# A change to a kernel

A Trainium2 kernel in raw Bass. Each change is traced through the code before it is run; then its result is given, and at the end why.

## The inputs

From the reference program:

~~~python
D_MODEL = 2048
BATCH = 1
SEQ = 256
DEPTH = 1
DEC_BATCH = 8
DEC_SEQ = 8
PAST_LEN = 2048
PAGE_SIZE = 128
MIX_WIDTH = D_MODEL
POOL_WIDTH = MIX_WIDTH // 2
POOL_WINDOWS = (2, 4, 8, 16)
POOL_GROUP = POOL_WIDTH // len(POOL_WINDOWS)
POOL_BUF = max(POOL_WINDOWS) - 1
RWKV_WIDTH = MIX_WIDTH - POOL_WIDTH
HEAD_DIM = 64
N_HEADS = RWKV_WIDTH // HEAD_DIM
DECAY_LORA = 64
AAA_LORA = 64
GATE_LORA = 160
SHIFT_WIDTH = 3 * RWKV_WIDTH + DECAY_LORA + AAA_LORA + GATE_LORA
PROJ_WIDTH = POOL_WIDTH + SHIFT_WIDTH
LNX_EPS = 64e-5
RMS_EPS = 1e-6
N_EXPERTS = 16
N_EXPERT_GROUPS = 4
EXPERTS_PER_GROUP = N_EXPERTS // N_EXPERT_GROUPS
TOP_K = 2
GROUP_SCORE_K = 2
D_EXPERT = D_MODEL // 2
MOE_BLOCK = 128
kernel_name = "hybrid_pool_rwkv7_moe_adaln_step"
~~~

The reference program's inputs, by name, type and shape:

~~~text
x_prompt: float32 [1, 256, 2048]
x_sample: float32 [8, 8, 2048]
state_wkv: float32 [1, 8, 16, 64, 64]
state_pool: float32 [1, 8, 15, 1024]
state_shift: float32 [1, 8, 3360]
c_prompt: float32 [1, 2048]
c_sample: float32 [8, 2048]
w_ada: float32 [1, 2048, 12288]
b_ada: float32 [1, 12288]
norm1_g: float32 [1, 2048]
norm2_g: float32 [1, 2048]
w_in: float32 [1, 2048, 4384]
w_pool: float32 [1, 4, 256, 256]
pool_scale: float32 [1, 1024]
mu_shift: float32 [1, 3360]
w0: float32 [1, 1024]
w2: float32 [1, 64, 1024]
a0: float32 [1, 1024]
a2: float32 [1, 64, 1024]
g2: float32 [1, 160, 1024]
k_k: float32 [1, 1024]
k_a: float32 [1, 1024]
r_k: float32 [1, 1024]
lnx_w: float32 [1, 1024]
lnx_b: float32 [1, 1024]
w_out: float32 [1, 2048, 2048]
w_router: float32 [2048, 16]
b_router: float32 [16]
w_gate: float32 [1, 16, 2048, 1024]
w_up: float32 [1, 16, 2048, 1024]
w_down: float32 [1, 16, 1024, 2048]
final_g: float32 [2048]
~~~

## The kernel

This version passes the check below. Parts that the changes do not touch are left out, as marked.

~~~python
from contextlib import ExitStack
import concourse.bass as bass
from concourse import mybir
from concourse.alu_op_type import AluOpType as ALU
ACT = mybir.ActivationFunctionType
AX = mybir.AxisListType
F32 = mybir.dt.float32
I32 = mybir.dt.int32
U32 = mybir.dt.uint32
P = 128
D = 2048
KT = D // P
# ... lines 13 to 24 left out
C = 64
# ... lines 26 to 30 left out
NE, NG, EPG = 16, 4, 4
FE = 1024
FT = FE // P
UNIT = 4096
SLOT = 64
MAXB = NE + (2 * T - 1) // SLOT
# ... lines 37 to 43 left out
def at(first, n=1):
    return slice(first, first + n) if isinstance(first, int) else bass.ds(first, n)
def earlier(eng, sem, turns, each=1):
    if not isinstance(turns, int) or turns > 0:
        eng.wait_ge(sem, turns * each)
class Order:
    def __init__(self, eng, sem, base=0):
        self.eng, self.sem, self.base, self.n = eng, sem, base, 0
    def did(self, ins):
        self.n += 1
        ins.then_inc(self.sem, 1)
        return ins
    def settle(self):
        self.eng.wait_ge(self.sem, self.base + self.n)
# ... lines 58 to 70 left out
def build(nc, A, O):
    ctx = ExitStack()
    with ctx:
        def sb(name, shape, dt=F32, scope=None):
            return (scope or ctx).enter_context(nc.sbuf_tensor(name, shape, dt))
        own = {}
        def sem(name, scope=None):
            handle = (scope or ctx).enter_context(nc.semaphore(name))
            own.setdefault(id(scope), []).append(handle)
            return handle
        PS = ctx.enter_context(nc.psum_tensor("PS", [P, 8, 512], F32))
# ... lines 82 to 110 left out
        ld_w = [sem(f"ld_w{j}") for j in range(4)]
        ld_wide = [sem(f"ld_wide{j}") for j in range(3)]
        s_wo = [sem(f"s_wo{j}") for j in range(4)]
        w_out = A["w_out"][0].rearrange("(k p) n -> p k n", p=P)
        wx = ring[:, 0:2 * P * KT].rearrange("p (j k n) -> p j k n", j=2, k=KT)
        s_wx = [sem(f"s_wx{j}") for j in range(2)]
        x_early = ring[:, 2 * P * KT:2 * P * KT + 3 * T].rearrange("p (k t) -> p k t", k=3)
        s_xe = sem("s_xe")
        zrow = silT[:, :, :].rearrange("p k n -> p (k n)")[:, 0:27 * NC9].rearrange("p (j c) -> p j c", j=27)
        shift_out = sem("shift_out")
        past_pe, past_ve, past_pool = (sem(n) for n in "past_pe past_ve past_pool".split())
        phase_a(nc, A, O, sb, sem, prep, locals())
# ... lines 123 to 125 left out
        phase_b(nc, A, O, sb, sem, heads, locals())
        clear(nc, own[id(heads)])
        heads.close()
        phase_mix(nc, A, O, sb, sem, locals())
def phase_a(nc, A, O, sb, sem, sc, G):
    PS, ident, eps, PT, bT, adaT, silT = (G[k] for k in "PS ident eps PT bT adaT silT".split())
# ... lines 132 to 135 left out
    with ExitStack() as es:
# ... lines 137 to 148 left out
        t_raw, raw_ev, raw_out = (sem(n, sc) for n in "t_raw raw_ev raw_out".split())
        ld_x = [sem(f"ld_x{i}", sc) for i in range(3)]
        ld_c, ld_s, ld_p, ld_b, ld_pool = (sem(n, sc) for n in "ld_c ld_s ld_p ld_b ld_pool".split())
        ld_a = [sem(f"ld_a{j}", sc) for j in range(3)]
        hlo_ok, w1_done = (sem(n, sc) for n in "hlo_ok w1_done".split())
        id_ready, prow_zero, cs_ready = (sem(n, sc) for n in "id_ready prow_zero cs_ready".split())
        t_par, t_c, t_s, t_pool, t_x, x_evac, ada_mm, ada_used = (
            sem(n, sc) for n in "t_par t_c t_s t_pool t_x x_evac ada_mm ada_used".split())
        ada_copied, ada_red, par_ev, c_ev, sq_done, sqrt_done, xs_done, gp_seq, ve_seq, sil_a, x_evac2 = (
            sem(n, sc) for n in "ada_copied ada_red par_ev c_ev sq_done sqrt_done xs_done gp_seq ve_seq sil_a x_evac2".split())
        block = es.enter_context(nc.Block())
        @block.sync
        def _(sp):
            sp.dma_start(crow[0:1, :], A["c_prompt"]).then_inc(ld_c, 16)
            sp.dma_start(crow[1:NC9, :], A["c_sample"]).then_inc(ld_c, 16)
            def unit(n):
                c0 = GROUPS[n // 4] * P
                if n >= 3:
                    sp.wait_ge(ada_used, n - 2)
                sp.dma_start(part[n % 3], w_ada4[n % 4, :, :, c0:c0 + 1024]).then_inc(ld_a[n % 3], 16)
# ... lines 169 to 189 left out
        def _(act):
# ... lines 191 to 205 left out
            for i, (t0, n) in enumerate(TILES):
                nc.scalar.activation(ss2[0:n, i:i + 1], ss[0:n, i:i + 1], ACT.Sqrt, bias=eps[0:n, 0:1],
                                     scale=1.0 / D).then_inc(sqrt_done, 1)
            for k in range(0, KT, 2):
                act.wait_ge(t_x, k + 1)
                nc.scalar.copy(hT[:, k, :], PS[:, 4 + k % 4, 0:T]).then_inc(x_evac, 1)
# ... lines 212 to 230 left out
        def _(pe):
# ... lines 232 to 246 left out
            def unit(n):
                if n % 4 == 0 and n:
                    pe.wait_ge(ada_copied, n // 4)
                pe.wait_ge(ld_a[n % 3], 16 * (n // 3) + 16)
                for k in range(4):
                    kt = 4 * (n % 4) + k
                    for c in range(2):
                        g = 2 * c + k % 2
                        m = nc.tensor.matmul(PS[32 * g:32 * g + 32, 0, :], silT[:, kt, :],
                                             part[n % 3][:, k, 512 * c:512 * c + 512], start=(kt < 2),
                                             stop=(kt >= KT - 2), skip_group_check=True)
                m.then_inc(ada_used, 1)
# ... lines 259 to 399 left out
def modulate(nc, ve, o, hT, gs, sh, here=None, done=None, ks=range(0, KT, 4)):
# ... lines 401 to 422 left out
def phase_b(nc, A, O, sb, sem, sc, G):
    PS, ident, eps, PT, bT, adaT, silT, catT = (G[k] for k in "PS ident eps PT bT adaT silT catT".split())
# ... lines 425 to 430 left out
    with ExitStack() as es:
        t = lambda name, shape, dt=F32: sb(name, shape, dt, scope=sc)
        s = lambda names: [sem(n, None if n in ("ld_lora", "ld_sraw", "out_w", "out_p", "out_l", "out_m") else sc)
# ... lines 434 to 476 left out
        ld_a2 = [ld_a2, sem("ld_a3", sc)]
# ... lines 478 to 497 left out
        def states_out(eng, i, landed, rows=(0, 1)):
# ... lines 499 to 512 left out
        def masks(ve, o):
            ve.wait_ge(k_iota, 6)
            tt, ts = nc.vector.tensor_tensor, nc.vector.tensor_scalar
# ... lines 516 to 673 left out
        def _(pe):
# ... lines 675 to 683 left out
            def mixed(j, k, i, whole):
# ... lines 685 to 689 left out
                for r in (slice(0, P),) if whole else half:
                    nc.tensor.matmul(PS[r, j, 0:T], G["wo"][:, j, k, r], catT[:, k, :], start=(k == 0), stop=False,
                                     skip_group_check=True)
# ... lines 693 to 758 left out
            def pair(i, last):
# ... lines 760 to 767 left out
                def summed(bank, ones_, right):
                    for r in half:
                        m = nc.tensor.matmul(W[bank][r, 0:T], ones_[:, r], right[:, :], start=True, stop=True,
                                             skip_group_check=True)
# ... lines 772 to 814 left out
                def each(bank, left, right, start, stop, chunks=NCH):
                    for c in range(chunks):
                        for h, r in enumerate(half):
                            m = nc.tensor.matmul(W[bank][r, c * C:(c + 1) * C], left(c, h), right(c, h),
                                                 start=(start and c == 0), stop=(stop and c == chunks - 1),
                                                 skip_group_check=True)
# ... lines 821 to 849 left out
                for h, r in enumerate(half):
                    m = nc.tensor.matmul(W[2][r, 4 * C:5 * C], sgy[:, 1, :], ident[:, r], start=False, stop=False,
                                         skip_group_check=True)
                m.then_inc(t_g, 1)
                for h, r in enumerate(half):
                    nc.tensor.matmul(W[3][r, 4 * C:5 * C], ident[:, r], sgy[:, 0, :], start=True, stop=False,
                                     skip_group_check=True)
                ada(i, 1, 1)
                pe.wait_ge(bd_ok, 6 * i + 6)
                for c in range(4):
# ... lines 860 to 882 left out
                    for h, r in enumerate(half):
                        m = nc.tensor.matmul(W[1][r, 0:C], bkt[:, c, r], uv[:, c, r], start=True, stop=True,
                                             skip_group_check=True)
# ... lines 886 to 922 left out
            for k in range(KT - 1):
                nc.tensor.matmul(PS[:, 3, 0:T], G["wo"][:, 3, k, :], catT[:, k, :], start=(k == 0), stop=False,
                                 skip_group_check=True)
# ... lines 926 to 928 left out
        def _(act):
            act.wait_ge(k_zero, 1)
            for q in range(8):
# ... lines 932 to 943 left out
                nc.scalar.copy(plast[:, q % 2, :], bank[:, T - P:T]).then_inc(pool_in, 1)
                act.wait_ge(pool_in, q + 1)
                act.sem_inc(pre_ev, 1)
                if q == 5:
                    act.wait_ge(t_pt, 4)
                    nc.scalar.copy(ptok[:, :], PS[:, 3, :]).then_inc(ptok_ev, 1)
# ... lines 950 to 954 left out
            nc.scalar.copy(ptok[:, :], PS[:, 3, :]).then_inc(ptok_ev, 1)
# ... lines 956 to 961 left out
            def pair(i, last):
# ... lines 963 to 983 left out
                nc.scalar.copy(gg[:, :], W[3][:, 0:T]).then_inc(lev, 1)
# ... lines 985 to 1001 left out
                nc.scalar.copy(asum[:, :], PS[:, 3, :]).then_inc(a_cp, 1)
                act.wait_ge(t_tok, i + 1)
                nc.scalar.copy(bkt[:, :, :].rearrange("p c j -> p (c j)"), span(2, 5 * P)).then_inc(tok_ev, 1)
# ... lines 1005 to 1010 left out
                nc.scalar.copy(sgy[:, :, :].rearrange("p x t -> p (x t)"), W[3][:, 0:P]).then_inc(sg_ev, 1)
                for c in range(4):
                    now = slice(0, 5, 4) if c == 0 else slice(c, c + 1)
                    act.wait_ge(t_g, 4 * i + c + 1)
                    nc.scalar.copy(gs_[:, now, :], cut(W[2][:, 0:T])[:, now, :]).then_inc(g_ev, 1)
                    act.wait_ge(t_u, 4 * i + c + 1)
                    nc.scalar.copy(uv[half[1], now, half[1]], cut(W[0][:, 0:T])[half[1], now, :]).then_inc(u_ev2, 1)
                    if c == 1:
                        act.wait_ge(a_half, 4 * i + 4)
                        act.wait_ge(a_turn, 2 * i + 1)
                        nc.scalar.copy(asum[:, :], PS[:, 3, :]).then_inc(a_cp, 1)
                act.wait_ge(t_y, i + 1)
                nc.scalar.copy(yw[:, :], W[3][:, 0:T]).then_inc(yt_ev, 1)
# ... lines 1024 to 1029 left out
                nc.scalar.copy(pout[:, :], W[2][0:C, 0:P]).then_inc(so_ev, 1)
                nc.scalar.copy(sout[:, :, :].rearrange("p b j -> p (b j)"), W[1]).then_inc(so_ev, 1)
# ... lines 1032 to 1041 left out
        def _(ve):
# ... lines 1043 to 1086 left out
            def first(i, o):
# ... lines 1088 to 1090 left out
            first(0, o)
            o.settle()
            base = o.n
            def pair(i, last):
# ... lines 1095 to 1174 left out
                for n in range(1, LEVELS + 1):
# ... lines 1176 to 1186 left out
                    elif n == 3:
# ... lines 1188 to 1191 left out
                        if not last:
                            first(i + 1, o)
                nc.vector.scalar_tensor_tensor(out=rk[:, :], in0=zr[:, :], scalar=pc[:, K_RK:K_RK + 1], in1=k2[:, :],
                                               op0=ALU.mult, op1=ALU.mult).then_inc(rk_ok, 1)
                for c in range(4):
# ... lines 1197 to 1200 left out
                    end = lam[:, C * c + C - 1:C * c + C]
                    if c == 0:
                        nc.vector.tensor_scalar(st[:, :], W[1][:, 0:C], end, None, ALU.mult).then_inc(st_ok, 1)
                    else:
                        nc.vector.scalar_tensor_tensor(out=st[:, :], in0=W[1][:, 0:C], scalar=end, in1=stl[:, :],
# ... lines 1206 to 1248 left out
            with ve.Fori(1, PAIRS - 1) as i:
                pair(i, False)
            pair(PAIRS - 1, True)
def phase_mix(nc, A, O, sb, sem, G):
    PS, ident, eps, PT, adaT, catT, ring, wo, w_out, s_wo, past_pe, past_pool, ld_w = (
        G[k] for k in "PS ident eps PT adaT catT ring wo w_out s_wo past_pe past_pool ld_w".split())
    x2 = sb("x2", [P, 3, D])
    h2 = sb("h2", [P, 3, D])
# ... lines 1257 to 1259 left out
    nine = slice(C, C + NC9)
    gtr = x2[nine, 2, :]
    xt_dram, gate_dram, x_early, s_xe = (G[k] for k in "xt_dram gate_dram x_early s_xe".split())
    chosen, scores, sel, wts, dest = (sb(n, [P, 3, NE]) for n in "chosen scores sel wts dest".split())
# ... lines 1264 to 1270 stand in the diff
    token9 = sb("token9", [P, 3, NC9])
    ss4 = sb("ss4", [P, 3, 4])
    ssq = sb("ssq", [P, 8])
    cat = catT[:, :, :].rearrange("p k t -> p (k t)")
    gtm = cat[:, 0:2 * D].rearrange("p (v n) -> p v n", v=2)
    (s_x, s_br, s_rt, o_own, p_own, u_wo, gated, x2t_ok, ht_ok, t_back, xr_ev, sq_t, acc_ok, t_ss, ss_ok,
     sd_ok, t_rt, rt_ev, t_sb, sb_ev, t_sr, sr_ev, t_lg, lg_ok, sc_ok, t_hb, hb_ev, ch_ok, t_pos, k_own, a_own,
     s_fg, s_fin, y_out, t_gt, s_ev, gt_ev, rz, t_sh, sh_ev, t_pb, pb_ev, g_out, s_gt, be_ok) = (
        sem("m_" + n) for n in ("s_x s_br s_rt o_own p_own u_wo gated x2t_ok ht_ok t_back xr_ev sq_t acc_ok t_ss "
                                "ss_ok sd_ok t_rt rt_ev t_sb sb_ev t_sr sr_ev t_lg lg_ok sc_ok t_hb hb_ev ch_ok t_pos "
                                "k_own a_own s_fg s_fin y_out t_gt s_ev gt_ev rz t_sh sh_ev t_pb pb_ev g_out s_gt be_ok").split())
    (pick_ok, t_pk, xs_ev, t_xt, xt_ev, act_ev, up_ev, t_at, at_ev, dn_ev, pw_ok, t_pw, pw_ev, t_sc, sc_ev,
     x_ok, p2, w_own, sq_ok, f_own, fin_own, yg_ok, xd_ok, xs0_ev, xt0_ev) = (
# ... lines 1284 to 1289 stand in the diff
    w_down = A["w_down"][0].rearrange("e (q p k) n -> e q p (k n)", q=4, p=P)
    def load_unit(eng, e, u):
        src = (w_gate, w_up)[u % 2][at(e), u // 2] if u < 8 else w_down[at(e), u - 8]
        eng.dma_start(ring[:, (u % 6) * UNIT:(u % 6 + 1) * UNIT], src.rearrange("e p n -> p (e n)")).then_inc(ld_e[u % 6], 16)
    shrow = ring[0:NC9, 3 * UNIT:3 * UNIT + 27 * P]
    def unit(u, n):
        return ring[:, (u % 6) * UNIT:(u % 6 + 1) * UNIT].rearrange("p (k n) -> p k n", n=n)
    def gather(pe, b, rows9=None):
        pe.wait_ge(pick_ok, b + 1)
        for i, (t0, n) in enumerate(TILES):
            m = nc.tensor.matmul(PS[nine, 7, 0:SLOT], token9[0:n, i, :], pick[0:n, i, :], start=(i == 0), stop=(i == 2))
        m.then_inc(t_pb, 1)
        for i in range(3):
            if i == 2:
                pe.wait_ge(pb_ev, b + 1)
                if rows9 is not None:
                    pe.wait_ge(rows9, 4)
            for c in range(4):
                m = nc.tensor.matmul(PS[C * (c % 2):C * (c % 2) + C, 4 + c // 2, :], pick[:, i, :], hrow[:, c, i, :],
                                     start=(i == 0), stop=(i == 2), skip_group_check=True)
        m.then_inc(t_pk, 1)
    def picked_shift(ve, b):
        ve.wait_ge(t_pb, b + 1)
        nc.vector.tensor_copy(pick[nine, 2, :], PS[nine, 7, 0:SLOT]).then_inc(pb_ev, 1)
    def picks(ve, b):
        earlier(ve, t_pk, b)
        for i in range(3):
            ts_ = nc.vector.tensor_scalar(pick2[:, i, :], slotf[:, :], d01[:, 0, i:i + 1], None, ALU.is_equal)
        ts_.then_inc(p2, 1)
        ve.wait_ge(p2, 2 * b + 1)
        for i, (t0, n) in enumerate(TILES):
            m = nc.vector.scalar_tensor_tensor(out=pick[0:n, i, :], in0=slotf[0:n, :], scalar=d01[0:n, 1, i:i + 1],
                                               in1=pick2[0:n, i, :], op0=ALU.is_equal, op1=ALU.add)
        m.then_inc(pick_ok, 1)
        ve.wait_ge(pick_ok, b + 1)
        nc.vector.tensor_scalar(slotf[:, :], slotf[:, :], float(SLOT), None, ALU.add).then_inc(p2, 1)
        ve.wait_ge(p2, 2 * b + 2)
# ... lines 1327 to 1335 left out
    sum4 = mt("sum4", [P, NE])
    pairT = cat[:, 2 * D:2 * D + KT * (32 + NC9)].rearrange("p (k c) -> p k c", k=KT)
    sb4, srt = mt("sb4", [P, NE]), mt("srt", [P, 3, NE])
# ... lines 1339 to 1344 left out
    lower, first, steps = mt("lower", [P, EPG, EPG]), mt("first", [P, NG]), mt("steps", [P, T // SLOT])
    count = mt("count", [P, NE])
    flat = over[:, :, :, :].rearrange("p a e j -> p (a e j)")
    full = flat[:, 0:NE * (T // SLOT)].rearrange("p (e k) -> p e k", e=NE)
    near, far = (flat[:, n:n + 3 * NE].rearrange("p (i e) -> p i e", i=3) for n in (96, 144))
    small = mt("small", [P, 16, 3])
    nb = mt("nb", [P, 4, NE])
    browt = mt("browt", [P, NE])
    be = sqb[0:1, :, :].rearrange("p j t -> p (j t)")[:, 0:32 * NE].rearrange("p (b e) -> p b e", b=32)
# ... lines 1354 to 1359 left out
    logit = mt("logit", [P, 3, NE])
# ... lines 1361 to 1363 left out
    def mix_sync(sp):
        sp.dma_start(mg[:, 3:KT, :], xt_dram[:, 3 * T:KT * T].rearrange("p (k t) -> p k t", t=T)).then_inc(s_x, 16)
        sp.wait_ge(rz, 1)
        sp.dma_start(wrt[:, :, 0:NE], A["w_router"].rearrange("(k p) e -> p k e", p=P)).then_inc(s_rt, 16)
        sp.dma_start(browt[:, :], A["b_router"].partition_broadcast(P)).then_inc(s_br, 16)
        for n in range(6, KT):
# ... lines 1370 to 1378 left out
            elif n in (10, 11, 13):
                if n == 11:
                    sp.wait_ge(u_wo, 6)
                elif n == 13:
# ... lines 1383 to 1387 left out
    def mix_gpsimd(pool):
# ... lines 1389 to 1398 left out
        own(nc.gpsimd.memset(hflat[:, 960 + KT * T:3 * D], 0.0))
# ... lines 1400 to 1425 left out
        for g in range(NG):
            own(nc.gpsimd.memset(first[:, g:g + 1], float(NG - g)))
# ... lines 1428 to 1438 left out
    def mix_tensor(pe):
        def product(g, j):
# ... lines 1441 to 1450 left out
            if n < 4:
                for h in range(2):
                    r = slice(64 * h, 64 * h + 64)
                    m = nc.tensor.matmul(PS[r, j, 0:T], w[:, KT - 1, r], catT[:, KT - 1, :], start=False,
                                         stop=True, skip_group_check=True)
# ... lines 1456 to 1461 left out
        def router(g, tiles=range(4)):
            pe.wait_ge(ht_ok, 4 * g + tiles[-1] + 1)
            for j in tiles:
                m = nc.tensor.matmul(PS[32 * j:32 * j + 32, 7, 0:T], wrt[:, 4 * g + j, :], hT[:, 4 * g + j, :],
                                     start=(g == 0), stop=(4 * g + j >= KT - 5), skip_group_check=True)
            if g == 3:
                m.then_inc(t_rt, 1)
        def shifts(first, last):
            for j in range(first, last):
# ... lines 1471 to 1557 left out
        nc.tensor.matmul(PS[:, 1, 112:160], ones[:, :], picked, start=True, stop=True, skip_group_check=True
# ... lines 1559 to 1568 left out
        gather(pe, 0, s_ev)
    def mix_scalar(act):
        nc.scalar.activation(ssq[:, 3:4], eps[:, 0:1], ACT.Sqrt)
        for h, (first, last) in enumerate(((0, 16), (16, 27))):
            act.wait_ge(t_sh, h + 1)
            nc.scalar.copy(shrow[:, first * P:last * P], PS[0:NC9, 4:8, :].rearrange("p c n -> p (c n)")
                           [:, 0:(last - first) * P]).then_inc(sh_ev, 1)
# ... lines 1576 to 1582 left out
        def rows(g):
            act.wait_ge(t_back, g + 1)
            for i, (t0, n) in enumerate(TILES):
                nc.scalar.copy(x2[0:n, i, 512 * g:512 * g + 512], PS[0:n, 4 + i, :]).then_inc(xr_ev, 1)
# ... lines 1587 to 1589 left out
        nc.scalar.copy(sb4[:, :], PS[:, 7, 320:336]).then_inc(sb_ev, 1)
        act.wait_ge(t_sr, 1)
        nc.scalar.copy(srt[:, :, :].rearrange("p i e -> p (i e)"), PS[:, 7, 336:384]).then_inc(sr_ev, 1)
# ... lines 1593 to 1600 left out
        nc.scalar.copy(rlg[0:96, 0:T], PS[0:96, 7, 0:T])
        nc.scalar.copy(rlg[96:P, 0:T], PS[96:P, 7, 0:T]).then_inc(rt_ev, 1)
        square(15)
        act.wait_ge(t_ss, 1)
        nc.scalar.activation(ssq[:, 4:7], PS[:, 4:7, 0:1].rearrange("p i o -> p (i o)"), ACT.Sqrt, bias=eps[:, 0:1], scale=1.0 / D
                             ).then_inc(ss_ok, 1)
        nc.scalar.activation(ssq[:, 7:8], eps[:, 0:1], ACT.Sigmoid)
        act.wait_ge(lg_ok, 1)
        nc.scalar.activation(scores[:, :, :], logit[:, :, :], ACT.Sigmoid).then_inc(sc_ok, 1)
        for q, (is_h, i, c) in enumerate(ROWS):
            n = TILES[i][1]
            act.wait_ge(t_hb, 3 * (q // 3) + 3)
            if is_h:
                m = nc.scalar.activation(hrow[0:n, c, i, :], PS[0:n, HB[q % 6], :], ACT.Copy, scale=ssq[0:n, 4 + i:5 + i])
            else:
                m = nc.scalar.copy(x2[0:n, i, 512 * c:512 * c + 512], PS[0:n, HB[q % 6], :])
            m.then_inc(hb_ev, 1)
        for c in range(4):
            act.wait_ge(t_gt, c + 1)
            nc.scalar.copy(hrow[nine, c, 2, :], PS[0:NC9, SB[c], :]).then_inc(s_ev, 1)
        for c in range(4):
            nc.scalar.copy(gtr[:, 512 * c:512 * c + 512], PS[32:32 + NC9, SB[c], :]).then_inc(gt_ev, 1)
    def mix_vector(ve):
        o = Order(ve, o_own)
        tt, ts = nc.vector.tensor_tensor, nc.vector.tensor_scalar
# ... lines 1626 to 1628 left out
        step(ts(gs2[:, :, :], adaT[:, SC_M:SC_M + KT, :], 1.0, None, ALU.add))
        step(tt(gs2[:, :, :], gs2[:, :, :], PT[:, R_G2:R_G2 + KT].unsqueeze(2).broadcast_to([P, KT, NC9]), ALU.mult))
        o.did(nc.vector.tensor_reduce(sum4[:, :], ident[:, :].rearrange("p (g e) -> p e g", g=4)[:, 0:NE, :], AX.X,
# ... lines 1632 to 1635 left out
        for n in range(KT):
# ... lines 1637 to 1649 left out
            o.did(ts(hT[:, n, 0:NP_TOK], out[:, 0:NP_TOK], gs2[:, n, 0:1], None, ALU.mult))
# ... lines 1651 to 1653 left out
        step(nc.vector.reciprocal(ssq[:, 4:7], ssq[:, 4:7]))
        ve.wait_ge(t_lg, 1)
        ve.wait_ge(sr_ev, 1)
        step(tt(logit[:, :, :], PS[:, 0:3, 0:NE],
                ssq[:, 4:7].unsqueeze(2).broadcast_to([P, 3, NE]), ALU.mult))
# ... lines 1659 to 1662 left out
        step(tt(sel[:, :, :], scores[:, :, :], browt[:, :].unsqueeze(1).broadcast_to([P, 3, NE]), ALU.add))
# ... lines 1664 to 1690 left out
        step(tt(eq, eq, first[:, :].unsqueeze(1).broadcast_to([P, 3, NG]), ALU.mult))
# ... lines 1692 to 1702 left out
        step(ts(small[:, 2, :], small[:, 2, :], 1e-37, None, ALU.max))
        step(nc.vector.reciprocal(small[:, 2, :], small[:, 2, :]))
        step(tt(wts[:, :, :], wts[:, :, :], small[:, 2, :].unsqueeze(2).broadcast_to([P, 3, NE]), ALU.mult))
        ve.wait_ge(t_pos, 1)
        step(nc.vector.tensor_reduce(count[:, :], PS[:, 1, 112:160].rearrange("p (i e) -> p e i", i=3), AX.X, ALU.add))
        step(tt(full[:, :, :], count[:, :].unsqueeze(2).broadcast_to([P, NE, T // SLOT]),
                steps[:, :].unsqueeze(1).broadcast_to([P, NE, T // SLOT]), ALU.is_gt))
# ... lines 1710 to 1712 left out
        step(ts(nb[:, 2, :], nb[:, 2, :], float(SLOT), None, ALU.mult))
        step(tt(dest[:, :, :], PS[:, 1, 64:112].rearrange("p (i e) -> p i e", e=NE),
                nb[:, 2, :].unsqueeze(1).broadcast_to([P, 3, NE]), ALU.add))
        big = 8192.0
        o.did(nc.vector.scalar_tensor_tensor(out=near[:, :, :], in0=dest[:, :, :], scalar=-big, in1=chosen[:, :, :],
                                             op0=ALU.add, op1=ALU.mult))
        o.did(nc.vector.scalar_tensor_tensor(out=far[:, :, :], in0=dest[:, :, :], scalar=1.0, in1=chosen[:, :, :],
                                             op0=ALU.add, op1=ALU.mult))
# ... lines 1721 to 1724 left out
        o.did(ts(d01[:, 0, :], d01[:, 0, :], big, None, ALU.add))
        o.did(ts(d01[:, 1, :], d01[:, 1, :], -1.0, None, ALU.add))
        o.settle()
        picks(ve, 0)
        picked_shift(ve, 0)
        o.did(tt(be[:, :, :], nb[0:1, 1, :].unsqueeze(1).broadcast_to([1, 32, NE]),
                 bnum[:, :].unsqueeze(2).broadcast_to([1, 32, NE]), ALU.is_le))
        o.did(tt(odd[:, :], bnum[:, 0:32:2], nb[0:1, 1, NE - 1:NE].broadcast_to([1, 16]), ALU.is_lt))
        for v, k in ((near, 0), (far, 1)):
            o.did(tt(v[:, :, :], dest[:, :, :], d01[:, k, :].unsqueeze(2).broadcast_to([P, 3, NE]), ALU.is_equal))
        o.settle()
        o.did(nc.vector.tensor_reduce(bef[:, :], be[:, :, :], AX.X, ALU.add))
        o.did(nc.vector.tensor_reduce(npair[:, 1:2], odd[:, :], AX.X, ALU.add))
        for v in (near, far):
# ... lines 1739 to 1750 stand in the diff
    with ExitStack() as es:
        t = lambda name, shape: sb(name, shape, scope=es)
        xs = t("xs", [P, 2, 512])
        xt = t("xt", [P, KT, SLOT])
        sgt = t("sgt", [P, FE // 2])
        att = t("att", [P, FT // 2, 2, SLOT])
        pw = t("pw", [P, 2, 3, SLOT])
        pwt = t("pwt", [P, T])
        ysb = t("ysb", [P, 4, 512])
        tmp = t("tmp", [P, 2, 512])
        fg = h2[:, 0, :]
# ... lines 1762 to 1767 stand in the diff
        last = [(i, *TILES[i], c) for i in (2, 0, 1) for c in range(4)]
        LB = (2, 3, 0, 1, 6, 7)
        ysg = ring[:, 0:D].rearrange("p (c n) -> p c n", c=4)
        @block.sync
        def _(sp):
            mix_sync(sp)
            for u in range(6, 12):
                sp.wait_ge(used[u % 6], 1)
                load_unit(sp, 0, u)
            sp.wait_ge(be_ok, 1)
            n = blocks(sp)
            with sp.Fori(1, n) as b:
                e = sp.value_load(bei[0:1, bass.ds(b, 1)], min_val=0, max_val=NE - 1)
# ... lines 1781 to 1789 stand in the diff
            for h in range(2):
                sp.wait_ge(s_fin, 3 + h)
                sp.dma_start(O["y_prompt"][0, P:2 * P, h * D // 2:(h + 1) * D // 2],
                             x2[:, 1, h * D // 2:(h + 1) * D // 2]).then_inc(y_out, 16)
            sp.wait_ge(y_out, 64)
        @block.tensor
        def _(pe):
            mix_tensor(pe)
            def gather_turn(b):
                pe.wait_ge(xs_ev, b + 1)
                for q in range(2):
                    for m_ in range(4):
                        m = nc.tensor.transpose(PS[:, 6 + q, m_ * P:(m_ + 1) * P], xs[:, q, m_:512:4], ident[:, :])
                m.then_inc(t_xt, 1)
            def send_back(j, r):
                i, t0, n_, c = back[r]
                if r == 0:
                    pe.wait_ge(dn_ev, j * 2)
                    pe.wait_ge(pw_ev, j * 2)
# ... lines 1809 to 1815 stand in the diff
                    for c in range(2):
                        u = 2 * q + c
                        pe.wait_ge(ld_e[u % 6], 32 * b + 16 * (u // 6) + 16)
                        for k in range(4):
                            for g in range(2):
                                m = nc.tensor.matmul(PS[C * g:C * g + C, c, :], xt[:, 4 * q + k, :],
                                                     unit(u, FE)[:, k, 512 * g:512 * g + 512],
                                                     start=(q == 0 and k == 0), stop=(q == 3 and k == 3),
                                                     skip_group_check=True)
                            if k == 3:
                                m.then_inc(used[u % 6], 1)
                            step = 4 * q + 2 * c + k // 2
                            if k % 2 and 1 <= step <= NBK and h == 0 and not isinstance(j, int):
# ... lines 1829 to 1842 stand in the diff
                for i in range(3):
                    m = nc.tensor.matmul(PS[side[h], 2, i * P:(i + 1) * P], pw[:, 0, i, :], ident[:, :],
# ... lines 1845 to 1861 stand in the diff
            gather_turn(0)
            pe.wait_ge(xt0_ev, 1)
            experts(0, 0)
# ... lines 1865 to 1879 stand in the diff
                    pe.wait_ge(xd_ok, r - 9)
                nc.tensor.matmul(PS[0:n_, LB[r % 6], :], pwt[:, t0:t0 + n_], (ysb if i == 2 else ysg)[:, c, :], start=True,
                                 stop=True).then_inc(t_sc, 1)
        @block.scalar
        def _(act):
            mix_scalar(act)
            def gather_out(b):
# ... lines 1887 to 1903 stand in the diff
                m.then_inc(dn_ev, 1)
            act.wait_ge(t_pk, 1)
            nc.scalar.copy(xs[:, 0, :], PS[:, 4, :]).then_inc(xs_ev, 1)
            act.wait_ge(t_xt, 1)
            nc.scalar.copy(xt[:, 8:16, :].rearrange("p (h m) s -> p m h s", h=2),
                           PS[:, 7, :].rearrange("p (m h s) -> p m h s", m=4, h=2)).then_inc(xt0_ev, 1)
            experts(0, 0)
# ... lines 1911 to 1919 stand in the diff
                    act.wait_ge(x_ok, n * NBK + r + 3)
                else:
                    act.wait_ge(xd_ok, r - 3)
                nc.scalar.activation(h2[0:n_, 1, 512 * c:512 * c + 512], x2[0:n_, i, 512 * c:512 * c + 512], ACT.Square,
                                     accum_out=ss4[0:n_, i, c:c + 1]).then_inc(sq_ok, 1)
                if c == 3:
                    act.wait_ge(f_own, r // 4 + 1)
                    nc.scalar.activation(ssq[0:n_, 4 + i:5 + i], ssq[0:n_, i:i + 1], ACT.Sqrt, bias=eps[0:n_, 0:1],
                                         scale=1.0 / D).then_inc(a_own, 1)
        @block.vector
        def _(ve):
            mix_vector(ve)
            def turned(b):
                ve.wait_ge(t_xt, b + 1)
                for q in range(2):
                    m = nc.vector.tensor_copy(xt[:, 8 * q:8 * q + 8, :].rearrange("p (h m) s -> p m h s", h=2),
                                              PS[:, 6 + q, :].rearrange("p (m h s) -> p m h s", m=4, h=2))
                m.then_inc(xt_ev, 1)
            def gated_rows(b, r):
                i, t0, n_, c = back[r]
                ve.wait_ge(t_sc, NBK * b + r + 1)
# ... lines 1941 to 1959 stand in the diff
            ve.wait_ge(t_xt, 1)
            nc.vector.tensor_copy(xt[:, 0:8, :].rearrange("p (h m) s -> p m h s", h=2),
                                  PS[:, 6, :].rearrange("p (m h s) -> p m h s", m=4, h=2)).then_inc(xt_ev, 1)
            experts(0, 0)
# ... lines 1964 to 1972 stand in the diff
                ve.wait_ge(sq_ok, 4 * at_ + 4)
                o.did(nc.vector.tensor_reduce(ssq[0:n_, i:i + 1], ss4[0:n_, i, :], AX.X, ALU.add))
            def inverse(at_, i):
                n_ = TILES[i][1]
                ve.wait_ge(a_own, at_ + 1)
                nc.vector.reciprocal(ssq[0:n_, 4 + i:5 + i], ssq[0:n_, 4 + i:5 + i]).then_inc(fin_own, 1)
                ve.wait_ge(fin_own, at_ + 1)
            def finish(i, lo, hi):
                n_ = TILES[i][1]
                xx = x2[0:n_, i, lo:hi]
                nc.vector.scalar_tensor_tensor(out=xx, in0=xx, scalar=ssq[0:n_, 4 + i:5 + i], in1=fg[0:n_, lo:hi],
                                               op0=ALU.mult, op1=ALU.mult).then_inc(s_fin, 1)
# ... lines 1985 to 1993 stand in the diff
                if i == 2:
                    ve.wait_ge(x_ok, n * NBK + r + 1)
                    nc.vector.tensor_tensor(tmp[0:n_, r % 2, :], PS[0:n_, LB[r % 6], :], gtm[0:n_, 1, 512 * c:512 * c + 512],
                                            ALU.mult).then_inc(sc_ev, 1)
                else:
                    xx = x2[0:n_, i, 512 * c:512 * c + 512]
                    nc.vector.tensor_tensor(xx, xx, PS[0:n_, LB[r % 6], :], ALU.add).then_inc(xd_ok, 1)
                if r == 8:
                    squares(0, 2)
# ... lines 2003 to 2009 stand in the diff
            squares(2, 1)
            inverse(2, 1)
            for h in range(2):
                finish(1, h * D // 2, (h + 1) * D // 2)
        @block.gpsimd
        def _(pool):
# ... lines 2016 to 2040 left out
            def add(b, r):
                i, t0, n_, c = back[r]
                pool.wait_ge(sc_ev, NBK * b + r + 3)
                xx = x2[0:n_, i, 512 * c:512 * c + 512]
                nc.gpsimd.tensor_tensor(xx, xx, tmp[0:n_, r % 2, :], ALU.add).then_inc(x_ok, 1)
            weights(0)
            weights(1)
            with pool.Fori(1, n) as j:
                for r in range(NBK):
                    add(j, r)
                weights(j * 2)
                weights(j * 2 + 1)
            for r in range(4):
                c = last[r][3]
# ... lines 2055 to 2060 stand in the diff
OUTPUTS = [("y_prompt", (1, NP_TOK, D)), ("y_sample", (NB, NL, D)), ("wkv_p", (1, 1, RW // HD, HD, HD)),
           ("pool_p", (1, 1, BUF, PW)), ("shift_p", (1, 1, SH)), ("wkv_s", (1, NB, RW // HD, HD, HD)),
           ("pool_s", (1, NB, BUF, PW)), ("shift_s", (1, NB, SH))]
def kernel(**inputs):
# ... lines 2065 to 2074 left out
~~~

## The check

Each version is built for the chip and then run in the instruction-level simulator with its race detector on. The run must end, and the outputs must be finite and agree with the reference within bounds. A version can fail by a data race, a semaphore race, a deadlock, NaN or inf, wrong values, a read of memory that it has not written, or a refusal by the build. The simulator fills memory that was never written with NaN and refuses most reads of bytes that still belong to an earlier tile.

## Change 1, to the kernel above

~~~diff
--- before.py
+++ after.py
@@ -1264,7 +1264,7 @@
     d01 = sb("d01", [P, 2, 3])
     w01 = sb("w01", [P, 2, 3])
     bei = sb("bei", [1, 64], I32)
-    odd, npair = sb("odd", [1, 16]), sb("npair", [1, 2])
+    odd, npair = sb("odd", [1, 16]), sb("npair", [1, 3])
     slotf, slotw = sb("slotf", [P, SLOT]), sb("slotw", [P, SLOT])
     pick = sb("pick", [P, 3, SLOT])
     pick2 = sb("pick2", [P, 3, SLOT])
@@ -1284,6 +1284,7 @@
         sem("e_" + n) for n in ("pick_ok t_pk xs_ev t_xt xt_ev act_ev up_ev t_at at_ev dn_ev pw_ok t_pw pw_ev "
                                 "t_sc sc_ev x_ok p2 w_own sq_ok f_own fin_own yg_ok xd_ok xs0_ev xt0_ev").split())
     ld_e = [sem(f"ld_e{j}") for j in range(6)]
+    dn_half, yl_ev, p_fin = (sem("e_" + n) for n in "dn_half yl_ev p_fin".split())
     used = [sem(f"used{j}") for j in range(6)]
     w_gate = A["w_gate"][0].rearrange("e (q p k) n -> e q p (k n)", q=4, p=P)
     w_up = A["w_up"][0].rearrange("e (q p k) n -> e q p (k n)", q=4, p=P)
@@ -1739,12 +1740,13 @@
             o.did(tt(v[:, :, :], v[:, :, :], wts[:, :, :], ALU.mult))
         o.settle()
         o.did(ts(npair[:, 0:1], npair[:, 1:2], 2.0, None, ALU.mult))
+        o.did(ts(npair[:, 2:3], npair[:, 1:2], -1.0, None, ALU.add))
         o.did(ts(bef[:, :], bef[:, :], float(NE - 1), None, ALU.min))
         for v, k in ((near, 0), (far, 1)):
             o.did(nc.vector.tensor_reduce(w01[:, k, :], v[:, :, :], AX.X, ALU.add))
         o.settle()
         o.did(nc.vector.tensor_copy(bei[:, 0:32], bef[:, :]))
-        o.did(nc.vector.tensor_copy(bei[:, 32:34], npair[:, :]))
+        o.did(nc.vector.tensor_copy(bei[:, 32:35], npair[:, :]))
         o.settle()
         ve.sem_inc(be_ok, 1)
     mixing.close()
@@ -1762,6 +1764,7 @@
         block = es.enter_context(nc.Block())
         blocks = lambda eng: eng.value_load(bei[0:1, 32:33], min_val=NE, max_val=MAXB + 1)
         pairs = lambda eng: eng.value_load(bei[0:1, 33:34], min_val=NE // 2, max_val=(MAXB + 1) // 2)
+        before_last = lambda eng: eng.value_load(bei[0:1, 34:35], min_val=NE // 2 - 1, max_val=(MAXB + 1) // 2 - 1)
         side = [slice(C * h, C * h + C) for h in range(2)]
         back = [(i, t0, n, c) for i, (t0, n) in enumerate(TILES) for c in range(4)]
         NBK = len(back)
@@ -1781,9 +1784,10 @@
                 for u in range(12):
                     sp.wait_ge(used[u % 6], 2 * b + u // 6)
                     load_unit(sp, e, u)
-            sp.wait_ge(t_pk, n + 1)
+            sp.wait_ge(t_pk, n)
             sp.dma_start(fg, A["final_g"].partition_broadcast(P)).then_inc(s_fg, 16)
             sp.wait_ge(s_fin, 1)
+            sp.wait_ge(p_fin, 2)
             sp.dma_start(O["y_sample"].rearrange("b l d -> (b l) d"), x2[0:C, 2, :]).then_inc(y_out, 16)
             sp.wait_ge(s_fin, 2)
             sp.dma_start(O["y_prompt"][0, 0:P], x2[:, 0, :]).then_inc(y_out, 16)
@@ -1809,7 +1813,7 @@
                 pe.wait_ge(sc_ev, NBK * j + r + 1)
                 nc.tensor.matmul(PS[0:n_, 2 + r % 2, :], pwt[:, t0:t0 + n_], ysb[:, c, :], start=True,
                                  stop=True).then_inc(t_sc, 1)
-            def experts(j, h):
+            def experts(j, h, end=False):
                 b = j * 2 + h
                 pe.wait_ge(xt_ev, b + 1)
                 for q in range(4):
@@ -1829,14 +1833,16 @@
                                 send_back(j, step - 1)
                 if h == 1:
                     pe.wait_ge(dn_ev, b)
-                gather(pe, b + 1)
+                if not end:
+                    gather(pe, b + 1)
                 pe.wait_ge(act_ev, 2 * b + 2)
                 pe.sem_inc(past_pe, 1)
                 for f in range(FT // 2):
                     m = nc.tensor.transpose(PS[:, 3, f * P:(f + 1) * P],
                                             sgt[:, 256 * (f // 2) + f % 2:256 * (f // 2) + 256:2], ident[:, :])
                 m.then_inc(t_at, 1)
-                gather_turn(b + 1)
+                if not end:
+                    gather_turn(b + 1)
                 pe.wait_ge(pw_ok, b + 1)
                 pe.wait_ge(sc_ev, NBK * j + NBK + 2)
                 pe.sem_inc(past_pe, 1)
@@ -1845,17 +1851,22 @@
                                          start=(i == 0), stop=(i == 2), skip_group_check=True)
                 m.then_inc(t_pw, 1)
                 pe.wait_ge(at_ev, b + 1)
-                pe.wait_ge(xs_ev, b + 2)
+                if not end:
+                    pe.wait_ge(xs_ev, b + 2)
                 for q in range(4):
                     u = 8 + q
                     pe.wait_ge(ld_e[u % 6], 32 * b + 32)
-                    for k in range(2):
-                        for c in range(4):
-                            m = nc.tensor.matmul(PS[C * (c % 2):C * (c % 2) + C, 4 + c // 2, :],
-                                                 att[:, 2 * (q % 2) + k, q // 2, :],
-                                                 unit(u, D)[:, k, 512 * c:512 * c + 512],
-                                                 start=(q == 0 and k == 0), stop=(q == 3 and k == 1),
-                                                 skip_group_check=True)
+                    order = [(k, c) for k in range(2) for c in range(4)]
+                    if end and q == 3:
+                        order = [(k, c) for v in range(2) for k in range(2) for c in (2 * v, 2 * v + 1)]
+                    for k, c in order:
+                        m = nc.tensor.matmul(PS[C * (c % 2):C * (c % 2) + C, 4 + c // 2, :],
+                                             att[:, 2 * (q % 2) + k, q // 2, :],
+                                             unit(u, D)[:, k, 512 * c:512 * c + 512],
+                                             start=(q == 0 and k == 0), stop=(q == 3 and k == 1),
+                                             skip_group_check=True)
+                        if end and q == 3 and (k, c) == (1, 1):
+                            m.then_inc(dn_half, 1)
                     m.then_inc(used[u % 6], 1)
             pe.sem_inc(t_sc, NBK)
             pe.wait_ge(xs0_ev, 1)
@@ -1865,15 +1876,18 @@
             experts(0, 1)
             pe.wait_ge(be_ok, 1)
             n = pairs(pe)
-            with pe.Fori(1, n) as j:
+            final = before_last(pe)
+            with pe.Fori(1, final) as j:
                 experts(j, 0)
                 experts(j, 1)
-            pe.wait_ge(dn_ev, n * 2)
+            experts(final, 0)
+            experts(final, 1, True)
             pe.wait_ge(pw_ev, n * 2)
-            pe.wait_ge(xt_ev, n * 2 + 1)
             for r, (i, t0, n_, c) in enumerate(last):
-                if r == 4:
-                    pe.wait_ge(yg_ok, 3)
+                if r < 4:
+                    pe.wait_ge(yl_ev, r + 1)
+                elif r < 8:
+                    pe.wait_ge(yg_ok, r - 2)
                 if 6 <= r < 10:
                     pe.wait_ge(sc_ev, n * NBK + r - 3)
                 elif r >= 10:
@@ -1887,17 +1901,24 @@
                 act.wait_ge(t_pk, b + 1)
                 nc.scalar.copy(xs[:, 0, :], PS[:, 4, :])
                 nc.scalar.copy(xs[:, 1, :], PS[:, 5, :]).then_inc(xs_ev, 1)
-            def experts(j, h):
+            def experts(j, h, end=False):
                 b = j * 2 + h
                 act.wait_ge(used[7 % 6], 2 * b + 2)
                 earlier(act, t_at, b)
                 nc.scalar.activation(sgt[:, :], PS[:, 0, :], ACT.Sigmoid).then_inc(up_ev, 1)
-                gather_out(b + 1)
+                if not end:
+                    gather_out(b + 1)
                 act.wait_ge(t_at, b + 1)
                 nc.scalar.copy(att[:, :, :, :].rearrange("p f g s -> p (f g s)"), PS[:, 3, :]).then_inc(at_ev, 1)
                 act.wait_ge(t_pw, b + 1)
                 act.wait_ge(t_sc, NBK * j + NBK)
                 nc.scalar.copy(pwt[side[h], :], PS[side[h], 2, 0:T]).then_inc(pw_ev, 1)
+                if end:
+                    for c in range(4):
+                        if c % 2 == 0:
+                            act.wait_ge(*((dn_half, 1), (used[11 % 6], 2 * b + 2))[c // 2])
+                        nc.scalar.copy(ysb[side[h], c, :], PS[side[c % 2], 4 + c // 2, :]).then_inc(yl_ev, 1)
+                    return
                 act.wait_ge(used[11 % 6], 2 * b + 2)
                 for c in range(2):
                     m = nc.scalar.copy(ysb[side[h], c::2, :], PS[side[c], 4:6, :])
@@ -1911,9 +1932,12 @@
             experts(0, 1)
             act.wait_ge(be_ok, 1)
             n = pairs(act)
-            with act.Fori(1, n) as j:
+            final = before_last(act)
+            with act.Fori(1, final) as j:
                 experts(j, 0)
                 experts(j, 1)
+            experts(final, 0)
+            experts(final, 1, True)
             nc.scalar.activation(ssq[:, 7:8], eps[:, 0:1], ACT.Sqrt)
             for r, (i, t0, n_, c) in enumerate(last):
                 if i == 2:
@@ -1941,19 +1965,22 @@
                 ve.wait_ge(x_ok, NBK * b + r + 1)
                 nc.vector.tensor_tensor(tmp[0:n_, r % 2, :], PS[0:n_, 2 + r % 2, :],
                                         gtm[0:n_, i // 2, 512 * c:512 * c + 512], ALU.mult).then_inc(sc_ev, 1)
-            def experts(j, h):
+            def experts(j, h, end=False):
                 b = j * 2 + h
-                picks(ve, b + 1)
+                if not end:
+                    picks(ve, b + 1)
                 if h == 0 and not isinstance(j, int):
                     ve.wait_ge(s_gt, 16 * NC9)
                     for r in range(NBK):
                         gated_rows(j, r)
-                picked_shift(ve, b + 1)
+                if not end:
+                    picked_shift(ve, b + 1)
                 ve.wait_ge(up_ev, b + 1)
                 nc.vector.tensor_tensor(sgt[:, :], sgt[:, :], PS[:, 0, :], ALU.mult).then_inc(act_ev, 1)
                 ve.wait_ge(act_ev, 2 * b + 1)
                 nc.vector.tensor_tensor(sgt[:, :], sgt[:, :], PS[:, 1, :], ALU.mult).then_inc(act_ev, 1)
-                turned(b + 1)
+                if not end:
+                    turned(b + 1)
             ve.sem_inc(sc_ev, 2 + NBK)
             ve.wait_ge(t_pk, 1)
             nc.vector.tensor_copy(xs[:, 1, :], PS[:, 5, :]).then_inc(xs0_ev, 1)
@@ -1964,9 +1991,12 @@
             experts(0, 1)
             ve.wait_ge(be_ok, 1)
             n = pairs(ve)
-            with ve.Fori(1, n) as j:
+            final = before_last(ve)
+            with ve.Fori(1, final) as j:
                 experts(j, 0)
                 experts(j, 1)
+            experts(final, 0)
+            experts(final, 1, True)
             o = Order(ve, f_own)
             def squares(at_, i):
                 n_ = TILES[i][1]
@@ -1985,9 +2015,10 @@
             prompt = gtm[:, 0, :].rearrange("p (c n) -> p c n", c=4)
             ve.wait_ge(used[0], n * 4)
             nc.vector.tensor_tensor(ysg[side[0], :, :], ysb[side[0], :, :], prompt[side[0], :, :], ALU.mult).then_inc(yg_ok, 1)
-            ve.wait_ge(dn_ev, n * 2)
-            for c in range(2):
-                nc.vector.tensor_tensor(ysg[side[1], c::2, :], PS[side[c], 4:6, :], prompt[side[c], c::2, :], ALU.mult
+            for c in range(4):
+                if c % 2 == 0:
+                    ve.wait_ge(*((dn_half, 1), (used[5], n * 4))[c // 2])
+                nc.vector.tensor_tensor(ysg[side[1], c, :], PS[side[c % 2], 4 + c // 2, :], prompt[side[c % 2], c, :], ALU.mult
                                         ).then_inc(yg_ok, 1)
             for r, (i, t0, n_, c) in enumerate(last):
                 ve.wait_ge(t_sc, n * NBK + r + 1)
@@ -2003,7 +2034,7 @@
                 if r == 9:
                     inverse(0, 2)
                     ve.wait_ge(s_fg, 16)
-                    finish(2, 0, D)
+                    finish(2, D // 2, D)
                     squares(1, 0)
             inverse(1, 0)
             finish(0, 0, D)
@@ -2055,6 +2086,12 @@
                 pool.wait_ge(sc_ev, n * NBK + r + 3)
                 xx = x2[0:C, 2, 512 * c:512 * c + 512]
                 nc.gpsimd.tensor_tensor(xx, xx, tmp[0:C, r % 2, :], ALU.add).then_inc(x_ok, 1)
+            pool.wait_ge(fin_own, 1)
+            pool.wait_ge(s_fg, 16)
+            xx = x2[0:C, 2, 0:D // 2]
+            nc.gpsimd.tensor_scalar(xx, xx, ssq[0:C, 6:7], None, ALU.mult).then_inc(p_fin, 1)
+            pool.wait_ge(p_fin, 1)
+            nc.gpsimd.tensor_tensor(xx, xx, fg[0:C, 0:D // 2], ALU.mult).then_inc(p_fin, 1)
 INPUTS = ["x_prompt", "x_sample", "state_wkv", "state_pool", "state_shift", "c_prompt", "c_sample", "w_ada", "b_ada",
           "norm1_g", "norm2_g", "w_in", "w_pool", "pool_scale", "mu_shift", "w0", "w2", "a0", "a2", "g2", "k_k", "k_a",
           "r_k", "lnx_w", "lnx_b", "w_out", "w_router", "b_router", "w_gate", "w_up", "w_down", "final_g"]
~~~

### Trace

1. The diff, hunk by hunk.
- `npair` grows to [1, 3].
- Semaphores `dn_half`, `yl_ev` and `p_fin` are new.
- `npair[:, 2:3]` holds pairs − 1, and `bei[:, 32:35]` is copied.
- `before_last` loads `bei[0:1, 34:35]`.
- SP waits `t_pk` n instead of n + 1 before loading `fg`, and waits `p_fin` 2 before the `y_sample` store.
- PE `experts(..., end)` skips the last `gather`, `gather_turn` and `xs_ev` wait. It reorders unit 11 and raises `dn_half`.
- The PE tail peels the last pair, drops the `dn_ev` and `xt_ev` waits, and adds `yl_ev` and per-chunk `yg_ok` waits.
- ACT `experts` end copies banks 4 and 5 into `ysb` in four pieces (`yl_ev`) and returns without `dn_ev`.
- VE `experts` end skips `picks`, `picked_shift` and `turned`. The `ysg` products now wait `dn_half` and `used[5]`.
- VE `finish(2, D // 2, D)` leaves the lower half of the rows to GpSimd, with two new ops.

2. Are the loop bounds right? `npair[:, 1:2]` is settled before pairs − 1 is formed, and a `settle` precedes the copy into `bei` (64 wide). With 8 pairs `final` = 7, so the loop runs j = 1..6 and the peeled pair is 7: blocks 14 and 15. `final` is a loaded value and not an `int`, so `not isinstance(j, int)` still runs `send_back` and `gated_rows` for pair 7. The counts stay whole.

3. Gather counts. Block 0 gathers once and each block except 15 gathers for the next, giving 16 increments of `t_pk`. SP waits for n = 16, the block count. If `fg` (`h2[:, 0, :]`) shares bytes with `hrow`, whose declaration is left out, its last gather is finished by then. `picks`, `gather`, `gather_out`, `gather_turn` and `turned` are all skipped together, so no engine waits for a missing partner.

4. Does PE overwrite banks 4 and 5 too early in block 15, with `xs_ev` b + 2 gone? The gather of block 15 was copied out before `gather_turn(15)` passed `pe.wait_ge(xs_ev, b + 1)`. Block 14's down product is covered by `if h == 1: pe.wait_ge(dn_ev, b)` with b = 15, which sits outside the `end` test. Both earlier readers are past.

5. The reordered unit 11 issues (0,0),(0,1),(1,0),(1,1), then (0,2),(0,3),(1,2),(1,3). After (1,1) every product of bank 4 is done. TensorE matmuls complete in program order, so `dn_half` 1 means bank 4 is final. The last matmul, (1,3), raises `used[5]`, reaching 2·15 + 2 = 32 = 4n. The sums and flags are unchanged.

6. Tail banks on PE are `LB = (2, 3, 0, 1, 6, 7)`. Bank 2 was read into `pwt` (`pw_ev` 2n) and bank 3 into `att` (`at_ev` 16). Banks 0 and 1 were read before `act_ev` 32. Banks 6 and 7 were last turned under `xt_ev` 16, waited at the start of block 15. Removing the `xt_ev` 17 wait fits the removed turn.

7. Operands of the tail. For r = 0..3, `yl_ev` r + 1 covers `ysb[side[1], c]`, and `ysb[side[0]]` is block 14, covered by `dn_ev` 15. For r = 4..7, `yg_ok` r − 2 is 2..5: one for the `side[0]` product plus chunks 0..3. The chunk address `PS[side[c % 2], 4 + c // 2, :]` matches the writer's `PS[C * (c % 2):..., 4 + c // 2, :]`.

8. VE reads `ysb[side[0]]` after `used[0]` 4n. The removed `turned(16)` used to follow PE's `dn_ev` 15 wait; is that order now lost? VE also waits `up_ev` 16 in block 15. ACT raises it after its block 14 copies, and the Trainium skill's PSUM page calls the ScalarE queue strict FIFO. ACT's copy pairs signal only on the last one, so the edge is of the kind the kernel relies on. It holds.

9. Who reads bank 4 after `dn_half`? ACT, block 15:
`act.wait_ge(*((dn_half, 1), (used[11 % 6], 2 * b + 2))[c // 2])` and then `nc.scalar.copy(ysb[side[h], c, :], PS[side[c % 2], 4 + c // 2, :])`.
VE, after its own block 15:
`ve.wait_ge(*((dn_half, 1), (used[5], n * 4))[c // 2])` and then `nc.vector.tensor_tensor(ysg[side[1], c, :], PS[side[c % 2], 4 + c // 2, :], ...)`.
For c = 0 both read partitions 0–63 of bank 4, and for c = 1 both read partitions 64–127. Bank 5 repeats this under `used[5]` 32.

10. Does anything order the two? The old VE line was `ve.wait_ge(dn_ev, n * 2)`, which came after ACT's last copy from those banks. ACT's new `yl_ev` is waited on only by PE. VE's `yg_ok` is waited on by PE, not ACT. VE's `used[0]` wait passes well before unit 11. ACT's preceding waits (`t_pw`, `t_sc`) concern PE. Both engines are normally parked on the same increment, so both start the same 512 columns of the same quadrants together.

11. Is read against read harmless? The Trainium skill's PSUM page says that two engines on the same bank and quadrant at once raise a collision, reads against reads included, and that ScalarE-read with VectorE-read collided on every execute. The printed splits elsewhere avoid it: at the start ACT takes bank 4 and VE bank 5 for `xs`, then ACT bank 7 and VE bank 6 for `xt`. This place has no such split.

12. GpSimd's added work. `fin_own` 1 follows the reciprocal of `ssq[0:64, 6]`, and `s_fg` 16 follows the `fg` load. The rows of `x2` were finished before ACT's squares (`x_ok`), which precede `sq_ok` and that reciprocal. VE writes columns 1024..2047 and GpSimd columns 0..1023. The two ops are joined by `p_fin` 1, and SP waits `p_fin` 2 with `s_fin` 1. All operands are in SBUF.

13. Weighing. The values, counts and ends are consistent, so neither a hang nor wrong sums is expected from ordering alone. The fault is the unordered pair of PSUM reads in banks 4 and 5 by ACT and VE, met right after `dn_half`. Some doubt stays over whether the detector counts two reads. The forecast is a PSUM bank conflict.

Verdict before the run: it fails with a data race (chance of passing: 40 in 100).

### Result

The version failed with a data race.

~~~text
PsumBankConflict: PSUM bank conflict (core 0): Activation READ(PS) and the earlier DVE READ(PS) both use PSUM bank 4, partitions 0-31, and nothing orders them: the earlier instruction is DVE instruction #1245 and engine Activation is only synchronized with DVE instructions through #1243.
Prior Instruction I-6692 : DVE TensorTensor wait:S[e_dn_half]>=1 out=[dt.float32@ring_set+1572864:[[24576, 64], [1, 512]]] in=[dt.float32@PS_set+2048:[[4096, 64], [1, 512]], dt.float32@catT_set:[[5120, 64], [1, 512]]] op=AluOpType.mult  update:S[e_yg_ok]++1
Current Instruction I-6073 : ACT TensorCopy wait:S[e_dn_half]>=1 out=[dt.float32@ysb_set+131072:[[2048, 64], [1, 512]]] in=[dt.float32@PS_set+2048:[[4096, 64], [1, 512]]]  update:S[e_yl_ev]++1
~~~

## Trying a fix

Steps 9 to 11 found it: ACT I-6073 and DVE I-6692 both wait `e_dn_half` 1 and read bank 4, and banks 4 and 5 repeat it for every `c`. VE must follow ACT's matching copy; `yl_ev` c + 1 already marks that point.

~~~diff
--- before.py
+++ after.py
@@ -2017,6 +2017,5 @@
             nc.vector.tensor_tensor(ysg[side[0], :, :], ysb[side[0], :, :], prompt[side[0], :, :], ALU.mult).then_inc(yg_ok, 1)
             for c in range(4):
-                if c % 2 == 0:
-                    ve.wait_ge(*((dn_half, 1), (used[5], n * 4))[c // 2])
+                ve.wait_ge(yl_ev, c + 1)
                 nc.vector.tensor_tensor(ysg[side[1], c, :], PS[side[c % 2], 4 + c // 2, :], prompt[side[c % 2], c, :], ALU.mult
                                         ).then_inc(yg_ok, 1)
~~~

Each VE product now starts after ACT's copy of the same half bank, and ACT's own wait on `dn_half` or `used[5]` carries PE's order with it. ACT's next copy reads the other two quadrants or the other bank. `yl_ev` reaches 4 and ACT waits on nothing from VE there, so no cycle arises. The remaining risk is a fault hidden behind this one, such as GpSimd's new ops or a left-out line that needs the last `dn_ev`. Chance of passing: 86 in 100.

The patched version passed the check.

The run confirms that waiting for `yl_ev` c + 1 orders the reported reads and that no other fault shows in this check; the patched version was not run on a chip. The patch cures the fault and keeps the four-piece split. VE's product for `c` may still run beside ACT's copy for `c + 1`, which reads other quadrants or the other bank; VE only loses the freedom to read a half bank before ACT has copied it. The GpSimd hunk passed only together with the rest, so no run tested it alone.

## Why change 1 failed

The rule, two engines on one PSUM bank and quadrant needing an order even for reads, comes from the Trainium skill's PSUM page, and the run bears it out. Before the change, `ve.wait_ge(dn_ev, n * 2)` held VE until ACT's last copy.

A chip would likely be harmed too (not run): the page reports ScalarE-read with VectorE-read colliding on 20 of 20 executes, with mostly wrong data.

The trace in hindsight. Steps 9 to 11 decided it. Step 13's doubt "whether the detector counts two reads" is settled: it does.

Step 1 is loose: "leaves the lower half of the rows to GpSimd" should be columns 0 to 1023 of all 64 rows (`x2[0:C, 2, 0:D // 2]`), as step 12 has it. The other counts recompute: `used[5]` 32, `yg_ok` 2 to 5, `t_pk` 16 for the example of 8 pairs.

Step 3 rested partly on `hrow`, whose declaration is left out. Step 8 leaned on queue order for `ysb[side[0]]`; the patched version keeps that line under the same waits and the checker accepted it, which settles nothing for a chip.

To carry over. When a change removes or splits a wait that kept two of TensorE, ScalarE and VectorE apart, list the PSUM bank and quadrants that each accesses. Where they share a bank and quadrant, find the waits that order the two accesses, directly or through another engine, since two reads collide as well.
